# A change to a kernel

A Trainium2 kernel in raw Bass. Each change is traced through the code before it is run; then its result is given, and at the end why.

## The inputs

From the reference program:

~~~python
D_MODEL = 1024
BATCH = 1
SEQ = 256
DEPTH = 1
DEC_BATCH = 8
DEC_SEQ = 1
PAST_LEN = 1024
PAGE_SIZE = 128
D_MIX = D_MODEL
HEAD_DIM = 64
POOL_WIDTH = D_MIX // 4
POOL_WINDOWS = (2, 4, 8, 16)
POOL_GROUP = POOL_WIDTH // len(POOL_WINDOWS)
POOL_BUF = max(POOL_WINDOWS) - 1
MOBA_WIDTH = D_MIX // 2
MOBA_HEADS = MOBA_WIDTH // HEAD_DIM
MOBA_BLOCK = 256
MOBA_TOPK = 3
MOBA_Q_CHUNK = 32
MEM_WIDTH = D_MIX - POOL_WIDTH - MOBA_WIDTH
MEM_HEADS = MEM_WIDTH // HEAD_DIM
MEM_LEN = 256
ROT_DIM = HEAD_DIM // 4
ROPE_THETA = 500000.0
D_FF = 2816
RMS_EPS = 1e-6
IN_COLS = POOL_WIDTH + 3 * MOBA_WIDTH + MEM_WIDTH
kernel_name = "hymba_pool_moba_memxattn_macaron_step"
_drawn_inputs = setup_inputs
def setup_inputs(seed: int = 0) -> dict:
    key = jax.random.key(seed)
    ks = jax.random.split(key, 32)
    n_pages = PAST_LEN // PAGE_SIZE
    n_used = DEC_BATCH * n_pages
    n_phys = n_used + n_used // 4
    f32 = jnp.float32
    def nrm(k, shape, scale=1.0):
        return jax.random.normal(k, shape, f32) * scale
    def gain(k, shape):
        return 1.0 + 0.05 * jax.random.normal(k, shape, f32)
    page_table = jax.random.permutation(ks[8], n_phys)[:n_used].reshape(DEC_BATCH, n_pages).astype(jnp.int32)
    return {
        "x_prompt": nrm(ks[0], (BATCH, SEQ, D_MODEL)),
        "x_sample": nrm(ks[1], (DEC_BATCH, DEC_SEQ, D_MODEL)),
        "mem_prompt": nrm(ks[2], (BATCH, MEM_LEN, D_MODEL)),
        "cache_k": nrm(ks[3], (DEPTH, n_phys, PAGE_SIZE, MOBA_HEADS, HEAD_DIM)),
        "cache_v": nrm(ks[4], (DEPTH, n_phys, PAGE_SIZE, MOBA_HEADS, HEAD_DIM)),
        "cache_mem_k": nrm(ks[5], (DEPTH, DEC_BATCH, MEM_LEN, MEM_HEADS, HEAD_DIM)),
        "cache_mem_v": nrm(ks[6], (DEPTH, DEC_BATCH, MEM_LEN, MEM_HEADS, HEAD_DIM)),
        "state_pool": nrm(ks[7], (DEPTH, DEC_BATCH, POOL_BUF, POOL_WIDTH)),
        "page_table": page_table,
        "ffn1_norm": gain(ks[9], (DEPTH, D_MODEL)),
        "ffn1_w_in": nrm(ks[10], (DEPTH, D_MODEL, 2 * D_FF), D_MODEL ** -0.5),
        "ffn1_w_out": nrm(ks[11], (DEPTH, D_FF, D_MODEL), D_FF ** -0.5),
        "mix_norm": gain(ks[12], (DEPTH, D_MODEL)),
        "w_in": nrm(ks[13], (DEPTH, D_MODEL, IN_COLS), D_MODEL ** -0.5),
        "pool_w": nrm(ks[14], (DEPTH, len(POOL_WINDOWS), POOL_GROUP, POOL_GROUP), POOL_GROUP ** -0.5),
        "pool_scale": 1.0 + 0.1 * jax.random.normal(ks[15], (DEPTH, POOL_WIDTH), f32),
        "q_norm": gain(ks[16], (DEPTH, HEAD_DIM)),
        "k_norm": gain(ks[17], (DEPTH, HEAD_DIM)),
        "mem_norm": gain(ks[18], (DEPTH, D_MODEL)),
        "mem_w_kv": nrm(ks[19], (DEPTH, D_MODEL, 2 * MEM_WIDTH), D_MODEL ** -0.5),
        "mem_q_norm": gain(ks[20], (DEPTH, HEAD_DIM)),
        "mem_k_norm": gain(ks[21], (DEPTH, HEAD_DIM)),
        "w_out": nrm(ks[22], (DEPTH, D_MIX, D_MODEL), D_MIX ** -0.5),
        "ffn2_norm": gain(ks[23], (DEPTH, D_MODEL)),
        "ffn2_w_in": nrm(ks[24], (DEPTH, D_MODEL, 2 * D_FF), D_MODEL ** -0.5),
        "ffn2_w_out": nrm(ks[25], (DEPTH, D_FF, D_MODEL), D_FF ** -0.5),
    }
def setup_inputs(seed=0):
    import zlib
    import numpy as np
    out = dict(_drawn_inputs(seed))
    spreads = {}
    factors = {'q_norm': 8.0, 'mem_q_norm': 8.0, 'ffn2_norm': 3.218}
    for name, (base, spread) in spreads.items():
        noise = np.random.default_rng([zlib.crc32(name.encode()), seed]).standard_normal(out[name].shape)
        drawn = base * np.exp(spread * noise) if base else spread * noise
        out[name] = __import__('jax').numpy.asarray(drawn.astype(out[name].dtype))
    for name, factor in factors.items():
        out[name] = (out[name] * factor).astype(out[name].dtype)
    return out
~~~

## The kernel

This version passes the check below. Parts that the changes do not touch are left out, as marked.

~~~python
from contextlib import ExitStack
import concourse.bass as bass
from concourse import mybir
import numpy as np
F32 = mybir.dt.float32
F32R = mybir.dt.float32r
BF16 = mybir.dt.bfloat16
I32 = mybir.dt.int32
ALU = mybir.AluOpType
ACT = mybir.ActivationFunctionType
AX = mybir.AxisListType
ds = bass.ds
P = 128
D = 1024
KT = D // P
DFF = 2816
HT = DFF // P
NS = 8
NP = 256
N = NS + NP
POOL, MOBA, MEM = 256, 512, 256
HD = 64
MH, CH = MOBA // HD, MEM // HD
PAST, PAGE, BLOCK = 1024, 128, 256
PAGES = PAST // PAGE
# ... lines 26 to 33 left out
RING = 4
U_MEM = 0
U_FFN1 = U_MEM + 4
U_WIN = U_FFN1 + 3 * HT
U_MIX = U_WIN + 16
U_FFN2 = U_MIX + KT
U_END = U_FFN2 + 3 * HT
# ... lines 41 to 46 stand in the diff
KV_STREAM = ([("k", b) for b in range(NS)] + [("mk", 0)] + [("v", b) for b in range(4)] + [("mv", 0)] +
             [("v", b) for b in range(4, NS)])
KV_AT = {kb: n for n, kb in enumerate(KV_STREAM)}
GP_PAGES = 6
def shape_constants():
# ... lines 52 to 55 left out
    pos = np.concatenate([np.arange(NP), np.full(P, PAST)]).astype(np.float32).reshape(3, P)
# ... lines 57 to 82 left out
def layer(nc, a):
    ctx = ExitStack()
    with ctx:
        cursor = [1152]
        def place(name, shape, dt=F32, at=None):
            size = 4 * int(np.prod(shape[1:]))
            if at is None:
                at = cursor[0]
                cursor[0] += -(-size // 64) * 64
            return nc.alloc_sbuf_tensor_at(name, list(shape), dt, offset=at)
        def sem(name):
            return ctx.enter_context(nc.semaphore(name))
        raw = place("raw", [P, RING, 1024])
        w_hi = place("w_hi", [P, RING, 1024], F32R)
        w_lo = place("w_lo", [P, RING, 1024], F32R)
        xT = place("xT", [P, KT, N])
        x_hi = place("x_hi", [P, KT, N], F32R)
        x_lo_at = cursor[0]
        x_lo = place("x_lo", [P, KT, N], F32R)
        rows = place("rows", [32, PAST + 8], at=x_lo_at)
        probT = place("probT", [P, 2, 2 * NP], at=x_lo_at + 4160)
# ... lines 104 to 109 stand in the diff
        rstd = place("rstd", [P, N])
        rot = place("rot", [P, 4, 2, MH * HALF_ROT], at=cursor[0])
        sg = place("sg", [P, 2, N])
        p_cols = place("p_cols", [P, 2, PAGES, 32], at=cursor[0])
        h_tmp = place("h_tmp", [P, 2, N])
# ... lines 115 to 118 left out
        ones = place("ones", [P, P])
        gains = place("gains", [P, 34])
# ... lines 121 to 152 left out
        at = [region]
# ... lines 154 to 160 left out
        memT = over("memT", [P, KT, NP])
        m_hi = over("m_hi", [P, KT, NP], F32R)
        m_lo = over("m_lo", [P, KT, NP], F32R)
        g_rows = over("g_rows", [34, P])
        at[0] = region
        qp = over("qp", [P, 2, 512])
        kp = over("kp", [P, 2, 512])
        vp = over("vp", [P, 2, 512])
        up = over("up", [P, 2, 512])
# ... lines 170 to 173 left out
        qT = over("qT", [P, 4, NP])
        kT = over("kT", [P, 4, NP])
        qmT = over("qmT", [P, 2, NP])
        mkT = over("mkT", [P, 2, NP])
# ... lines 178 to 180 left out
        bank = [banks[:, i, :] for i in range(8)]
# ... lines 182 to 184 left out
        raw_loaded = [sem(f"raw_loaded{i}") for i in range(RING)]
# ... lines 186 to 188 left out
        g_turned, gains_ready = sem("g_turned"), sem("gains_ready")
        m_turned, memT_ready = sem("m_turned"), sem("memT_ready")
        x_turned, res_ready = sem("x_turned"), sem("res_ready")
        sq_ready, ss_ready, root_ready, rstd_ready = sem("sq_ready"), sem("ss_ready"), sem("root_ready"), sem("rstd_ready")
        xn_ready, xhi_ready, xlo_ready = sem("xn_ready"), sem("xhi_ready"), sem("xlo_ready")
# ... lines 194 to 196 left out
        proj_done, proj_evac = sem("proj_done"), sem("proj_evac")
        vec_step = sem("vec_step")
        var_ready, sqh_ready, sd_ready, nrm_ready = sem("var_ready"), sem("sqh_ready"), sem("sd_ready"), sem("nrm_ready")
        qb_psum, qb_ready, gp_done, k_used, v_used = sem("qb_psum"), sem("qb_ready"), sem("gp_done"), sem("k_used"), sem("v_used")
        qk_turned, qkT_ready = sem("qk_turned"), sem("qkT_ready")
# ... lines 202 to 224 left out
        def kv_wait(eng, kind, b):
            n = KV_AT[(kind, b)]
            eng.wait_ge(kv_loaded[n % KV_SLOTS], kv_level(n))
# ... lines 228 to 231 left out
        def y_rows(eng, g):
            eng.wait_ge(y_turned, g + 1)
            if g < 2:
                dst, src = kv[0:NS, 0, g * 512:(g + 1) * 512], bank[g][0:NS, :]
            else:
                dst, src = kv[:, 1, (g - 2) * 512:(g - 1) * 512], bank[g][:, :]
            if eng is act_engine[0]:
                eng.activation(dst, src, ACT.Copy).then_inc(y_ready, 1)
            else:
                eng.tensor_copy(dst, src).then_inc(y_ready, 1)
        act_engine = [None]
        TURN_BANKS = (0, 1, 2, 0, 2, 3)
        PV_ORDER = (0, 2, 1)
        PV_USED = {0: 4, 2: 5, 1: 9}
# ... lines 246 to 256 stand in the diff
            def load_unit(n0, j, i, src):
                n = n0 + j
                if not (isinstance(i, int) and n + 4 * i < RING):
                    sp.wait_ge(lo_ready, 4 * i + n - RING + 1)
                sp.dma_start(raw[:, n % RING, :].rearrange("p (k c) -> p k c", k=src.shape[1]), src)\
                    .then_inc(raw_loaded[n % RING], 16)
            def ffn_in_units(f, lo, hi):
                n0 = (U_FFN1, U_FFN2)[f]
                with sp.Fori(lo, hi) as i:
# ... lines 266 to 279 left out
            def load_kv(n):
                kind, b = KV_STREAM[n]
                if n >= KV_SLOTS:
# ... lines 283 to 285 left out
                    else:
                        sp.wait_ge(v_used, V_ORDER.index(wb if was == "v" else "mem") + 1)
# ... lines 288 to 313 left out
            for dst, name in ((rope, "rope"), (samp, "samp"), (delta, "delta"), (back, "back"), (rank, "rank"),
                              (causal, "causal"), (band, "band")):
                sp.dma_start(dst[:], a[name]).then_inc(c_loaded, 16)
            sp.dma_start(ext[NS:P, :], a["state_pool"][0].rearrange("b j c -> (b j) c")).then_inc(c_loaded, 16)
            sp.wait_ge(const_set, 1)
            for g in range(4):
                lo = HD * (g % 2)
                sp.dma_start(pool_wd[lo:lo + HD, g // 2, lo:lo + HD], a["pool_w"][0, g]).then_inc(poolw_loaded, 16)
            sp.dma_start(a["state_out"][0, :, 0:BUF - 1, :], a["state_pool"][0, :, 1:BUF, :]).then_inc(stored, 16)
            sp.wait_ge(pg_loaded, 16)
            for s, (lo, hi) in enumerate(((0, 5), (5, 8), (8, 11))):
# ... lines 325 to 333 stand in the diff
                    return
                sp.wait_ge(lo_ready, U_WIN + r - RING + 1)
                dst = raw[:, (U_WIN + r) % RING, :].rearrange("p (k c) -> p k c", k=2)
                last = POOL + 3 * MOBA
                sp.dma_start(dst[:, :, 0:256], w_in[:, 2 * j:2 * j + 2, 0:256]).then_inc(raw_loaded[(U_WIN + r) % RING], 16)
                sp.dma_start(dst[:, :, 256:512], w_in[:, 2 * j:2 * j + 2, last:last + 256])\
                    .then_inc(raw_loaded[(U_WIN + r) % RING], 16)
# ... lines 341 to 351 left out
            sp.wait_ge(nrm_ready, 7)
            sp.wait_ge(proj_evac, 12)
            sp.dma_start(a["k_out"][0, 0].rearrange("(t p) h d -> p t (h d)", p=P), kp[:]).then_inc(mid_stored, 16)
# ... lines 355 to 359 left out
            sp.dma_start(a["buf_out"][0, 0], up[P - BUF:P, 1, 0:POOL]).then_inc(mid_stored, 16)
            sp.dma_start(a["ks_out"][0, :, 0].rearrange("b h d -> b (h d)"), ks[:]).then_inc(mid_stored, 16)
            sp.dma_start(a["vs_out"][0, :, 0].rearrange("b h d -> b (h d)"), vs[:]).then_inc(mid_stored, 16)
            sp.dma_start(a["state_out"][0, :, BUF - 1, :], us[:, 0:POOL]).then_inc(mid_stored, 16)
# ... lines 364 to 374 left out
        def _(pool):
            pool.memset(pool_wd[:], 0.0).then_inc(const_set, 1)
# ... lines 377 to 382 stand in the diff
                    slot = kv_wait(pool, "k", b)
                    k_rows = kv[:, slot, 0:GP_PAGES * 512].rearrange("p (t c) -> p t c", c=512)
                    pool.tensor_tensor(k_rows, k_rows, qb[:, b % QB, :].unsqueeze(1).to_broadcast([P, GP_PAGES, 512]),
                                       ALU.mult).then_inc(gp_done, 1)
                else:
                    g = b - NS
                    slot = kv_wait(pool, "mk", 0)
# ... lines 390 to 395 stand in the diff
                n = n0 + j
                act.wait_ge(raw_loaded[n % RING], raw_level(n, i))
                if not (isinstance(i, int) and n + 4 * i < RING):
                    act.wait_ge(w_used, 4 * i + n - RING + 1)
                act.activation(w_hi[:, n % RING, :], raw[:, n % RING, :], ACT.Copy).then_inc(hi_ready, 1)
            def norm_squares(inst, src, cols, order, ready, base):
                if inst:
                    act.wait_ge(xlo_ready, KT * inst)
                for idx, m in enumerate(order):
                    act.wait_ge(ready, base + idx + 1)
                    act.activation(tmp[:, m, 0:cols], src[:, m, :], ACT.Square).then_inc(sq_ready, 1)
            def norm_root(inst, cols, bk):
# ... lines 408 to 417 stand in the diff
            def table(func, k):
                act.activation(dummy[:, k:k + 1], dummy[:, 3:4], func)
            def ffn(f):
# ... lines 421 to 425 left out
                        split(n0 + 3 + 2 * s, 0, i)
                        silu(f, i * 2 + s, s)
# ... lines 428 to 433 stand in the diff
            def head_squares(inst, buf):
                if inst:
                    act.wait_ge(var_ready, inst)
                act.activation(sq_h[0:buf.shape[0], 0:buf.shape[1], 0:buf.shape[2]], buf, ACT.Square).then_inc(sqh_ready, 1)
            def evac(nb_, tts=range(3)):
                for tt in tts:
                    if tt < 2:
                        act.wait_ge(proj_done, 2 * nb_ + tt + 1)
                    else:
                        act.wait_ge(w_used, U_WIN + 4 * nb_ + 4)
                    src = bank[3 * (nb_ % 2) + tt]
                    if tt == 0:
                        act.activation((qs, ks, vs, us)[nb_][:], src[0:NS, :], ACT.Copy).then_inc(proj_evac, 1)
                    else:
                        act.activation((qp, kp, vp, up)[nb_][:, tt - 1, :], src[:, :], ACT.Copy).then_inc(proj_evac, 1)
            def queries(b):
# ... lines 450 to 452 left out
                act.activation(qb[:, b % QB, :], bank[6][:, :], ACT.Copy).then_inc(qb_ready, 1)
# ... lines 454 to 456 left out
            for g in range(4):
                act.wait_ge(m_turned, g + 1)
                act.activation(memT[:, 2 * g:2 * g + 2, :].rearrange("p k c -> p (k c)"), bank[g][:, :], ACT.Copy)\
# ... lines 460 to 484 stand in the diff
            head_squares(0, qs[:].unsqueeze(1))
            split(U_WIN + 4)
            head_sd(0, NS, MH)
            split(U_WIN + 5)
            split(U_WIN + 6)
            queries(0)
            split(U_WIN + 7)
            evac(0, [1, 2])
            queries(1)
            act.wait_ge(proj_evac, 3)
# ... lines 495 to 503 left out
            act.wait_ge(proj_evac, 6)
# ... lines 505 to 511 left out
            split(U_WIN + 14)
            queries(5)
            split(U_WIN + 15)
# ... lines 515 to 519 left out
            head_squares(4, mem_kv[:, :, 0:256])
            head_sd(4, P, 2 * CH)
# ... lines 522 to 540 stand in the diff
                        act.activation(sg[:, pr, :], bank[4 + pr][:, 0:N], ACT.Copy).then_inc(pooled_ready, 1)
                    for pr in range(2):
                        act.wait_ge(pool_psum, pr + 1)
                        act.activation(tmp[:, pr, :], bank[4 + pr][:, 0:N], ACT.Copy, scale=gains[:, 32 + pr:33 + pr])\
                            .then_inc(pool_ready, 1)
                elif what == "HA":
# ... lines 547 to 550 left out
                    for h in range(2):
                        for t in range(2):
                            n = keys_of(k, t)
                            act.activation(prob[:, h, t, 0:n], bank[h][:, t * NP:t * NP + n], ACT.Exp, scale=SCALE,
                                           bias=nb[:, k % 2, h, t:t + 1], accum_out=sm[:, k % 2, h, t:t + 1]).then_inc(exp_done, 1)
                elif what == "HB":
                    act.wait_ge(pT_psum, k + 1)
                    if k:
# ... lines 559 to 564 stand in the diff
                    if k + 2 < NS + 4:
                        queries(k + 2)
                elif what == "SA":
# ... lines 568 to 570 left out
                    if k < 2:
                        act.activation(rows[:, 0:512], bank[4][0:32, :], ACT.Copy).then_inc(rows_ready, 1)
                        act.activation(rows[:, 512:1024], bank[(5, 6)[k]][0:32, :], ACT.Copy).then_inc(rows_ready, 1)
                        act.activation(rows[:, 1024:1025], bank[7][0:32, 256:257], ACT.Copy).then_inc(rows_ready, 1)
                    else:
                        act.activation(rows[:, 0:NP], bank[4][0:32, 0:NP], ACT.Copy).then_inc(rows_ready, 1)
# ... lines 577 to 581 left out
                elif what == "SD":
                    act.wait_ge(p_psum, k + 1)
                    if k < 2:
                        act.activation(p_cols[:, k % 2, :, :].rearrange("p t c -> p (t c)"), bank[4][:, 0:256], ACT.Copy)\
                            .then_inc(pcols_ready, 1)
                        act.activation(p_own8[:, k, :], bank[7][0:NS, 320:352], ACT.Copy).then_inc(pcols_ready, 1)
# ... lines 588 to 590 left out
                elif what == "Y":
                    act.wait_ge(v_used, PV_USED[k])
                    act.activation(y_rows_s[:], bank[5][:, :], ACT.Copy).then_inc(yr_ready, 1)
# ... lines 594 to 596 left out
            for m in range(KT):
                act.activation(x_hi[:, m, :], tmp[:, m, :], ACT.Copy).then_inc(cat_hi, 1)
            table(ACT.Sqrt, 1)
            for r in range(2, KT + 2):
# ... lines 601 to 607 stand in the diff
        @block.vector
        def _(vec):
# ... lines 610 to 614 left out
            def split(n0, j=0, i=0):
                n = n0 + j
# ... lines 617 to 637 stand in the diff
                        vec.wait_ge(out_done, (KT - 1) * inst + idx + 1)
                    else:
                        vec.wait_ge(w_used, last + 1)
                    vec.scalar_tensor_tensor(out=xT[:, m, :], in0=bank[m][:, 0:N], scalar=weight, in1=xT[:, m, :],
                                             op0=ALU.mult, op1=ALU.add).then_inc(res_ready, 1)
# ... lines 643 to 661 left out
            def heads_var(inst, nrows, nt, nh):
                vec.wait_ge(sqh_ready, inst + 1)
                if inst:
                    vec.wait_ge(sd_ready, inst)
# ... lines 666 to 669 left out
            def heads_scale(inst, buf, nt, nh, gain, rope_at):
                nrows = buf.shape[0]
                vec.wait_ge(sd_ready, inst + 1)
                chain(vec.reciprocal(rs_h[0:nrows, 0:nt * nh], sd_h[0:nrows, 0:nt * nh]))
                heads = buf.rearrange("p t (h d) -> p t h d", d=HD)
                for step in range(2):
                    for t in range(nt):
# ... lines 677 to 679 left out
                        if step and rope_at is None and t == nt - 1:
                            one.then_inc(nrm_ready, 1)
# ... lines 682 to 699 left out
                vec.tensor_tensor(x2, r[2], r[3], ALU.add).then_inc(nrm_ready, 1)
            def own_keys(hf):
# ... lines 702 to 706 left out
                vec.tensor_tensor(own_e[:], delta[:, 4 * hf:4 * hf + 4, :], own8[:].unsqueeze(1).to_broadcast([NS, 4, MH]),
                                  ALU.mult).then_inc(own_ready, 1)
            def key_logits(b):
                if b < NS:
                    slot = kv_wait(vec, "k", b)
                    vec.wait_ge(qb_ready, b + 1)
                    part = kv[:, slot, GP_PAGES * 512:PAGES * 512].rearrange("p (t c) -> p t c", c=512)
# ... lines 714 to 718 left out
                    part = kv[:, slot, 0:GP_PAGES * 512].rearrange("p (t h d) -> p t h d", d=HD, h=MH)
                    vec.tensor_reduce(logits[:, 0:GP_PAGES, b, :], part, AX.X, ALU.add).then_inc(k_used, 1)
# ... lines 721 to 729 left out
            vec.tensor_copy(gains[:], bank[4][:, 0:34]).then_inc(gains_ready, 1)
            for m in range(KT):
# ... lines 732 to 745 stand in the diff
            vec.tensor_copy(mem_kv[:, 1, :], bank[5][:, :]).then_inc(gu_free, 1)
            ffn(0)
            for r in range(2):
# ... lines 749 to 755 stand in the diff
            vec.tensor_copy(causal_b[:], causal[:]).then_inc(mask_ready, 1)
            heads_var(0, NS, 1, MH)
            split(U_WIN + 4)
            heads_scale(0, qs[:].unsqueeze(1), 1, MH, 0, 2)
            for r in range(5, 8):
                split(U_WIN + r)
            key_logits(0)
            split(U_WIN + 8)
            heads_var(1, P, 2, MH)
            split(U_WIN + 9)
# ... lines 766 to 778 left out
            split(U_WIN + 14)
            split(U_WIN + 15)
# ... lines 781 to 785 left out
            heads_scale(4, mem_kv[:, :, 0:256], 2, CH, 3, None)
            heads_var(5, NS, 1, CH)
# ... lines 788 to 794 stand in the diff
                    vec.wait_ge(sc_ready, k + 1)
                    if k < MH // 2:
                        vec.tensor_reduce(mx[:, k % 2, :, 0], banks[:, 0:2, 0:P], AX.X, ALU.max).then_inc(vec_step, 1)
                        chained[0] += 1
                        chain(vec.tensor_reduce(mx[:, k % 2, :, 1], banks[:, 0:2, NP:2 * NP], AX.X, ALU.max))
                    else:
                        chain(vec.tensor_reduce(mx[:, k % 2], banks[:, 0:2, :].rearrange("p h (t c) -> p h t c", t=2), AX.X, ALU.max))
                    vec.tensor_scalar(nb[:, k % 2], mx[:, k % 2], -SCALE, None, ALU.mult).then_inc(nb_ready, 1)
                elif what == "HB":
# ... lines 804 to 814 left out
                elif what == "SB":
# ... lines 816 to 830 left out
                    vec.tensor_scalar(stats[:, 15:16], stats[:, 14:15], -SCALE, None, ALU.mult).then_inc(smn_ready, 1)
# ... lines 832 to 844 left out
                elif what == "Y":
                    vec.wait_ge(yr_psum, PV_ORDER.index(k) + 1)
                    for two in range(2):
                        r = slice(HD * two, HD * two + HD)
                        if k < 2:
                            for b4 in range(4):
                                first = b4 * (P + MH) + two
                                some = vec.tensor_copy(tmp[r, 2:6, 4 * k + b4],
                                                       bank[5][r, first:first + 3 * 34 + 1:34])
                        else:
                            for hp in range(2):
                                first = 34 * hp + two
                                some = vec.tensor_copy(tmp[r, 6 + hp, 0:NS], bank[5][r, first:first + 7 * 68 + 1:68])
                        some.then_inc(ys_ready, 1)
            for m in range(KT):
                vec.wait_ge(cat_hi, m + 1)
                vec.tensor_tensor(x_lo[:, m, :], tmp[:, m, :], x_hi[:, m, :].bitcast(F32), ALU.subtract).then_inc(cat_lo, 1)
# ... lines 862 to 868 stand in the diff
            for g in range(0, 6, 2):
                y_rows(vec, g)
        @block.tensor
        def _(pe):
# ... lines 873 to 876 left out
            def weights(slot, c0, c1):
                return w_hi[:, slot, c0:c1], w_lo[:, slot, c0:c1]
            def sum_squares(inst, cols, order, bk):
                for idx, m in enumerate(order):
                    pe.wait_ge(sq_ready, KT * inst + idx + 1)
                    mm = pe.matmul(bank[bk][:, 0:cols], ones[:], tmp[:, m, 0:cols], start=(idx == 0), stop=(idx == KT - 1))
                mm.then_inc(ss_ready, 1)
            def turn(out, in_, k=P):
# ... lines 885 to 900 stand in the diff
                for k in range(2):
                    outer(n0 + k, n0 + k, hidden(k), k == 0, False, f if k == 0 else None,
# ... lines 903 to 909 left out
            def outer(n, unit, x, start, stop, first_of, ready):
                pe.wait_ge(lo_ready, unit + 1)
                ready()
                for idx, m in enumerate(M_ORDER):
                    if first_of is not None and m == 0:
                        pe.wait_ge(gu_free, 2 + HT * (first_of + 1))
                    mm = three(bank[m][:, 0:N], weights(n % RING, m * P, (m + 1) * P), x, start, stop)
                    if stop and idx < KT - 1:
                        mm.then_inc(out_done, 1)
                mm.then_inc(w_used, 1)
            def project(nb_, j, tts=range(3)):
                r = 4 * nb_ + j
                if j == 0 and nb_ >= 2:
                    pe.wait_ge(proj_evac, 3 * (nb_ - 1))
                pe.wait_ge(lo_ready, U_WIN + r + 1)
# ... lines 925 to 937 stand in the diff
                    pe.wait_ge(qb_ready, b)
                if b < NS:
# ... lines 940 to 949 left out
            turn(bank[4][:, 0:34], g_rows[:], 34).then_inc(g_turned, 1)
# ... lines 951 to 957 left out
            for m in range(KT):
                bk = X_BANKS[m]
                if bk < 4:
                    pe.wait_ge(memT_ready, bk + 1)
                if bk == 4:
                    pe.wait_ge(gains_ready, 1)
                turn(bank[bk][:, 0:NS], x_rows[0:NS, 0, m * P:(m + 1) * P], NS)
                for t in range(2):
                    mm = turn(bank[bk][:, NS + t * P:NS + (t + 1) * P], x_rows[:, 1 + t, m * P:(m + 1) * P])
                mm.then_inc(x_turned, 1)
# ... lines 968 to 989 stand in the diff
            for j in range(4):
                project(0, j, [1, 2])
# ... lines 992 to 994 left out
            for nb_ in range(1, 4):
                for j in range(4):
# ... lines 997 to 1021 stand in the diff
                    for g in range(4):
                        out, r = bank[4 + g // 2], slice(HD * (g % 2), HD * (g % 2) + HD)
                        u0, u1 = (up[:, t, g * HD:(g + 1) * HD] for t in range(2))
                        pe.matmul(out[r, NS:NS + P], u0, band[:, g, 0:P], start=True, stop=True)
                        pe.matmul(out[r, NS + P:N], u1, band[:, g, P + EDGE:], start=True, stop=False)
# ... lines 1027 to 1031 left out
                    for pr in range(2):
                        pe.wait_ge(pooled_ready, pr + 1)
                        pe.matmul(bank[4 + pr][:, 0:N], pool_wd[:, pr, :], sg[:, pr, :], start=True, stop=True).then_inc(pool_psum, 1)
                elif what == "HA":
                    if k in (0, MH // 2):
                        pe.wait_ge(qkT_ready, 4 if k == 0 else 6)
# ... lines 1038 to 1043 left out
                    for t in range(2):
# ... lines 1045 to 1049 left out
                        if masked:
                            c0 = t * (NP + P)
# ... lines 1052 to 1054 left out
                elif what == "HB":
# ... lines 1056 to 1059 left out
                    else:
                        pe.wait_ge(qkT_ready, 6)
# ... lines 1062 to 1118 left out
                elif what == "V":
                    if k == 0:
                        pe.wait_ge(rows_ready, 3)
                    if k == "mem":
# ... lines 1123 to 1125 left out
                        for b2 in range(4):
                            for t in range(2):
                                for two in range(2):
                                    for hp in range(2):
                                        part = 32 * (2 * two + hp)
                                        c0 = (2 * b2 + two) * 512 + t * 256 + hp * P
                                        mm = pe.matmul(bank[5][part:part + 32, b2 * P:(b2 + 1) * P], pm_cols[:, t, :],
                                                       kv[:, slot, c0:c0 + P], start=(t == 0), stop=(t == 1))
                    else:
                        half, b4 = k // 4, k % 4
                        pe.wait_ge(pcols_ready, 2 * half + 2)
# ... lines 1137 to 1139 left out
                        for t in range(PAGES + 1):
                            for hp in range(4):
                                out = bank[5][32 * hp:32 * hp + 32, b4 * P:(b4 + 1) * P]
                                if t < PAGES:
                                    c0 = t * 512 + hp * P
# ... lines 1145 to 1158 left out
            pe.wait_ge(res_ready, 4 * KT)
# ... lines 1160 to 1187 left out
~~~

## The check

Each version is built for the chip and then run in the instruction-level simulator with its race detector on. The run must end, and the outputs must be finite and agree with the reference within bounds. A version can fail by a data race, a semaphore race, a deadlock, NaN or inf, wrong values, a read of memory that it has not written, or a refusal by the build. The simulator fills memory that was never written with NaN and refuses most reads of bytes that still belong to an earlier tile.

## Change 1, to the kernel above

~~~diff
--- before.py
+++ after.py
@@ -41,6 +41,7 @@
 LEAD = 2
 X_BANKS = (5, 6, 7, 0, 1, 2, 3, 4)
 M_ORDER = (4, 5, 6, 7, 0, 1, 2, 3)
+J_ORDER = (2, 3, 0, 1)
 KV_SLOTS = 4
 QB = 3
 HELD = 6
@@ -104,6 +105,7 @@
         band = place("band", [P, 4, 2 * P + EDGE])
         tmp = place("tmp", [P, KT, N])
         mem_kv = place("mem_kv", [P, 2, 512])
+        m_tmp = place("m_tmp", [P, KT, NP], at=cursor[0] + 4 * 3 * PAGES * 512)
         kv = place("kv", [P, KV_SLOTS, PAGES * 512])
         y_rows_s = place("y_rows_s", [P, 512], at=cursor[0])
         root = place("root", [P, N])
@@ -246,11 +248,18 @@
         def keys_of(pair, t):
             return P if pair < MH // 2 and t == 0 else NP
         def steps(eng):
-            yield from [("XQ", 0), ("L", 6), ("HA", 0), ("POOL", 0), ("XM", 0), ("SA", 0), ("L", 7), ("SB", 0), ("SC", 0),
-                        ("HA", 1), ("HB", 0), ("L", 8), ("SD", 0), ("L", 9), ("V", 0), ("HA", 2), ("L", 10), ("L", 11),
-                        ("HB", 1), ("V", 1), ("SA", 1), ("SB", 1), ("HA", 3), ("SC", 1), ("HB", 2), ("V", 2), ("SD", 1),
-                        ("SA", 2), ("SB", 2), ("HA", 4), ("SC", 2), ("HB", 3), ("V", 3), ("Y", 0), ("SD", 2), ("HA", 5),
-                        ("HB", 4), ("V", "mem"), ("Y", 2), ("HB", 5), ("V", 4), ("V", 5), ("V", 6), ("V", 7), ("Y", 1)]
+            for what, k in [("L", 6), ("R", 0), ("POOL", 0), ("XM", 0), ("SA", 0), ("L", 7), ("SB", 0), ("L", 8), ("SC", 0),
+                            ("L", 9), ("R", 1), ("L", 10), ("L", 11), ("SD", 0), ("V", 0), ("R", 2), ("V", 1), ("SA", 1),
+                            ("SB", 1), ("R", 3), ("SC", 1), ("V", 2), ("SD", 1), ("SA", 2), ("SB", 2), ("R", 4), ("SC", 2),
+                            ("V", 3), ("Y", 0), ("SD", 2), ("R", 5), ("V", "mem"), ("Y", 2), ("R", 6), ("V", 4), ("V", 5),
+                            ("V", 6), ("V", 7), ("Y", 1)]:
+                if what != "R":
+                    yield what, k
+                    continue
+                for part in {"tensor": ("HA", "HB"), "vector": ("HB", "HA"), "scalar": ("HB", "HA", "HX")}[eng]:
+                    p = k if part == "HA" else k - 1
+                    if 0 <= p < 6:
+                        yield part, p
         block = ctx.enter_context(nc.Block())
         @block.sync
         def _(sp):
@@ -325,9 +334,10 @@
                 ffn_in_units(0, lo, hi)
                 load_kv(s)
             ffn_out_units(0)
+            sp.wait_ge(xlo_ready, KT)
             load_kv(3)
             def load_projection(r):
-                j = r % 4
+                j = J_ORDER[r % 4]
                 if r < 12:
                     c0 = POOL + MOBA * (r // 4)
                     load_unit(U_WIN, r, 0, w_in[:, 2 * j:2 * j + 2, c0:c0 + 512])
@@ -377,6 +387,14 @@
             pool.memset(ones[:], 1.0).then_inc(const_set, 1)
             pool.memset(eps_col[:], EPS).then_inc(const_set, 1)
             pool.memset(dummy[:], 1.0).then_inc(const_set, 1)
+            def norm_lo(inst, src, hi, lo, cols, order):
+                for idx, m in enumerate(order):
+                    pool.wait_ge(xhi_ready, KT * inst + idx + 1)
+                    pool.tensor_tensor(lo[:, m, :], src[:, m, 0:cols], hi[:, m, :].bitcast(F32), ALU.subtract)\
+                        .then_inc(xlo_ready, 1)
+            norm_lo(0, m_tmp, m_hi, m_lo, NP, range(KT))
+            norm_lo(1, tmp, x_hi, x_lo, N, range(KT))
+            norm_lo(2, tmp, x_hi, x_lo, N, M_ORDER)
             for b in range(NS + 4):
                 pool.wait_ge(qb_ready, b + 1)
                 if b < NS:
@@ -390,6 +408,7 @@
                     m_keys = kv[:, slot, g * 1024:(g + 1) * 1024].rearrange("p (b t c) -> p b t c", b=2, t=2)
                     q_two = qb[:, b % QB, :].rearrange("p (b c) -> p b c", b=2).unsqueeze(2).to_broadcast([P, 2, 2, 256])
                     pool.tensor_tensor(m_keys, m_keys, q_two, ALU.mult).then_inc(gp_done, 1)
+            norm_lo(3, tmp, x_hi, x_lo, N, M_ORDER)
         @block.scalar
         def _(act):
             def split(n0, j=0, i=0):
@@ -408,10 +427,10 @@
                 act.wait_ge(ss_ready, inst + 1)
                 act.activation(root[:, 0:cols], bank[bk][:, 0:cols], ACT.Sqrt, bias=eps_col[:, 0:1],
                                scale=1.0 / D).then_inc(root_ready, 1)
-            def norm_hi(inst, dst, cols, order):
+            def norm_hi(inst, dst, src, cols, order):
                 for idx, m in enumerate(order):
                     act.wait_ge(xn_ready, KT * inst + idx + 1)
-                    act.activation(dst[:, m, :], tmp[:, m, 0:cols], ACT.Copy).then_inc(xhi_ready, 1)
+                    act.activation(dst[:, m, :], src[:, m, 0:cols], ACT.Copy).then_inc(xhi_ready, 1)
             def silu(f, c, s):
                 act.wait_ge(w_used, (U_FFN1, U_FFN2)[f] + 2 * c + 2)
                 act.activation(sg[:, s, :], bank[2 * s][:, 0:N], ACT.Silu).then_inc(silu_ready, 1)
@@ -428,6 +447,13 @@
                 with act.Fori(0, 5) as i:
                     for j in range(4):
                         split(n0 + 2 * HT + LEAD, j, i)
+            def turned(groups):
+                for g in groups:
+                    dst = (qT, qT, kT, kT, qmT, mkT)[g]
+                    act.wait_ge(qk_turned, g + 1)
+                    half = 2 * (g % 2) if g < 4 else 0
+                    act.activation(dst[:, half:half + 2, :].rearrange("p k c -> p (k c)"), bank[TURN_BANKS[g]][:, :],
+                                   ACT.Copy).then_inc(qkT_ready, 1)
             def head_sd(inst, nrows, width):
                 act.wait_ge(var_ready, inst + 1)
                 act.activation(sd_h[0:nrows, 0:width], var_h[0:nrows, 0:width], ACT.Sqrt).then_inc(sd_ready, 1)
@@ -460,25 +486,24 @@
                     .then_inc(memT_ready, 1)
             for k in range(KT):
                 act.wait_ge(memT_ready, k // 2 + 1)
-                act.activation(tmp[:, k, 0:NP], memT[:, k, :], ACT.Square).then_inc(sq_ready, 1)
+                act.activation(m_tmp[:, k, :], memT[:, k, :], ACT.Square).then_inc(sq_ready, 1)
             split(0)
+            norm_root(0, NP, 6)
+            norm_hi(0, m_hi, m_tmp, NP, range(KT))
             split(1)
-            norm_root(0, NP, 6)
-            norm_hi(0, m_hi, NP, range(KT))
+            norm_squares(1, xT, N, range(KT), res_ready, 0)
             split(2)
-            split(3)
-            norm_squares(1, xT, N, range(KT), res_ready, 0)
             norm_root(1, N, 7)
-            norm_hi(1, x_hi, N, range(KT))
-            split(4)
-            split(5)
+            norm_hi(1, x_hi, tmp, N, range(KT))
+            for r in range(3, 6):
+                split(r)
             ffn(0)
             table(ACT.Sqrt, 1)
             for r in range(3):
                 split(U_WIN + r)
             norm_squares(2, xT, N, M_ORDER, res_ready, KT)
             norm_root(2, N, 4)
-            norm_hi(2, x_hi, N, M_ORDER)
+            norm_hi(2, x_hi, tmp, N, M_ORDER)
             split(U_WIN + 3)
             evac(0, [0])
             act.wait_ge(proj_evac, 1)
@@ -522,19 +547,15 @@
             evac(3)
             act.wait_ge(proj_evac, 12)
             head_squares(5, us[:, 256:512].unsqueeze(1))
+            turned(range(4))
             act.activation(ext[0:NS, :], us[:, 0:POOL], ACT.Copy).then_inc(ext_ready, 1)
             head_sd(5, NS, CH)
             head_squares(6, up[:, :, 256:512])
             head_sd(6, P, 2 * CH)
             table(ACT.Exp, 2)
-            for what, k in steps(act):
-                if what in ("XQ", "XM"):
-                    for g in range(4) if what == "XQ" else (4, 5):
-                        dst = (qT, qT, kT, kT, qmT, mkT)[g]
-                        act.wait_ge(qk_turned, g + 1)
-                        half = 2 * (g % 2) if g < 4 else 0
-                        act.activation(dst[:, half:half + 2, :].rearrange("p k c -> p (k c)"), bank[TURN_BANKS[g]][:, :],
-                                       ACT.Copy).then_inc(qkT_ready, 1)
+            for what, k in steps("scalar"):
+                if what == "XM":
+                    turned((4, 5))
                 elif what == "POOL":
                     for pr in range(2):
                         act.wait_ge(pooled_psum, pr + 1)
@@ -559,6 +580,7 @@
                         act.wait_ge(pv_done, k)
                     n = 3 * P if k < MH // 2 else 4 * P
                     act.activation(probT[:, :, 0:n], banks[:, 2:4, 0:n], ACT.Copy).then_inc(probT_ready, 1)
+                elif what == "HX":
                     act.wait_ge(pv_done, k + 1)
                     act.activation(tmp[:, 2 + k, NS:N], bank[7][:, 0:NP], ACT.Copy).then_inc(head_ready, 1)
                 elif what == "L":
@@ -601,7 +623,7 @@
                 split(U_MIX + r)
             norm_squares(3, xT, N, M_ORDER, res_ready, 2 * KT)
             norm_root(3, N, 4)
-            norm_hi(3, x_hi, N, M_ORDER)
+            norm_hi(3, x_hi, tmp, N, M_ORDER)
             ffn(1)
             for g in range(1, 6, 2):
                 y_rows(act, g)
@@ -617,21 +639,13 @@
                 vec.wait_ge(hi_ready, 4 * i + n + 1)
                 vec.tensor_tensor(w_lo[:, n % RING, :], raw[:, n % RING, :], w_hi[:, n % RING, :].bitcast(F32),
                                   ALU.subtract).then_inc(lo_ready, 1)
-            def norm(inst, src, g0, hi, lo, cols, order):
+            def norm(inst, src, g0, dst, cols, order):
                 vec.wait_ge(root_ready, inst + 1)
                 vec.reciprocal(rstd[:, 0:cols], root[:, 0:cols]).then_inc(rstd_ready, 1)
                 vec.wait_ge(rstd_ready, inst + 1)
-                order = list(order)
-                for idx in range(KT + 1):
-                    if idx < KT:
-                        m = order[idx]
-                        vec.scalar_tensor_tensor(out=tmp[:, m, 0:cols], in0=src[:, m, :], scalar=gains[:, g0 + m:g0 + m + 1],
-                                                 in1=rstd[:, 0:cols], op0=ALU.mult, op1=ALU.mult).then_inc(xn_ready, 1)
-                    if idx >= 1:
-                        m = order[idx - 1]
-                        vec.wait_ge(xhi_ready, KT * inst + idx)
-                        vec.tensor_tensor(lo[:, m, :], tmp[:, m, 0:cols], hi[:, m, :].bitcast(F32), ALU.subtract)\
-                            .then_inc(xlo_ready, 1)
+                for m in order:
+                    vec.scalar_tensor_tensor(out=dst[:, m, 0:cols], in0=src[:, m, :], scalar=gains[:, g0 + m:g0 + m + 1],
+                                             in1=rstd[:, 0:cols], op0=ALU.mult, op1=ALU.mult).then_inc(xn_ready, 1)
             def residual(inst, last, weight):
                 for idx, m in enumerate(M_ORDER):
                     if idx < KT - 1:
@@ -732,14 +746,14 @@
                 vec.wait_ge(x_turned, m + 1)
                 vec.tensor_copy(xT[:, m, :], bank[X_BANKS[m]][:, 0:N]).then_inc(res_ready, 1)
             split(0)
+            vec.wait_ge(gains_ready, 1)
+            norm(0, memT, 16, m_tmp, NP, range(KT))
             split(1)
-            vec.wait_ge(gains_ready, 1)
-            norm(0, memT, 16, m_hi, m_lo, NP, range(KT))
             split(2)
-            split(3)
-            norm(1, xT, 0, x_hi, x_lo, N, range(KT))
-            split(4)
-            split(5)
+            vec.wait_ge(xhi_ready, KT)
+            norm(1, xT, 0, tmp, N, range(KT))
+            for r in range(3, 6):
+                split(r)
             vec.wait_ge(kvm_done, 1)
             vec.tensor_copy(mem_kv[:, 0, :], bank[4][:, :]).then_inc(gu_free, 1)
             vec.wait_ge(w_used, 4)
@@ -749,7 +763,7 @@
                 split(U_WIN + r)
             residual(0, U_WIN - 1, 0.5)
             split(U_WIN + 2)
-            norm(2, xT, 8, x_hi, x_lo, N, M_ORDER)
+            norm(2, xT, 8, tmp, N, M_ORDER)
             split(U_WIN + 3)
             vec.wait_ge(c_loaded, 16 * 12)
             vec.tensor_copy(ident_b[:], ident[:]).then_inc(mask_ready, 1)
@@ -788,7 +802,7 @@
             heads_scale(5, us[:, 256:512].unsqueeze(1), 1, CH, 2, None)
             heads_var(6, P, 2, CH)
             heads_scale(6, up[:, :, 256:512], 2, CH, 2, None)
-            for what, k in steps(vec):
+            for what, k in steps("vector"):
                 if what == "L":
                     key_logits(k)
                 elif what == "HA":
@@ -862,7 +876,7 @@
             for r in range(2, KT + 2):
                 split(U_MIX + r)
             residual(1, U_FFN2 - 1, 1.0)
-            norm(3, xT, 24, x_hi, x_lo, N, M_ORDER)
+            norm(3, xT, 24, tmp, N, M_ORDER)
             vec.wait_ge(mid_stored, 16 * MID_STORES)
             ffn(1)
             residual(2, U_END - 1, 0.5)
@@ -885,16 +899,18 @@
                 return pe.transpose(out, in_, ident[0:k, 0:k])
             def ffn(f):
                 n0, inst = (U_FFN1, U_FFN2)[f], (1, 3)[f]
-                pe.wait_ge(xlo_ready, KT * (inst + 1))
+                order = list((range(KT), M_ORDER)[f])
                 with pe.Fori(0, HT // 2) as i:
                     for s in range(2):
                         pe.wait_ge(gu_free, i * 2 + (s + HT * f + 1))
                         for half in range(2):
                             j = 2 * s + half
                             pe.wait_ge(lo_ready, i * 4 + (n0 + j + 1))
-                            for k in range(KT):
+                            for idx, k in enumerate(order):
+                                if j == 0:
+                                    pe.wait_ge(xlo_ready, KT * inst + idx + 1)
                                 mm = three(bank[j][:, 0:N], weights((n0 + j) % RING, k * P, (k + 1) * P),
-                                           (x_hi[:, k, :], x_lo[:, k, :]), k == 0, k == KT - 1)
+                                           (x_hi[:, k, :], x_lo[:, k, :]), idx == 0, idx == KT - 1)
                             mm.then_inc(w_used, 1)
                 n0 += 2 * HT
                 hidden = lambda k: tuple(h[:, ds(k, 1), :].rearrange("p a n -> p (a n)") for h in (h_hi, h_lo))
@@ -925,13 +941,32 @@
                 for tt in tts:
                     c0 = (0, NS, NS + P)[tt]
                     for kk in range(2):
-                        k = 2 * j + kk
+                        k = 2 * J_ORDER[j] + kk
+                        if nb_ == 0 and tt == 0:
+                            pe.wait_ge(xlo_ready, 2 * KT + 2 * j + kk + 1)
                         mm = three(bank[3 * (nb_ % 2) + tt][:, :], (x_hi[:, k, c0:c0 + P], x_lo[:, k, c0:c0 + P]),
-                                   weights((U_WIN + r) % RING, kk * 512, kk * 512 + 512), k == 0, k == KT - 1)
+                                   weights((U_WIN + r) % RING, kk * 512, kk * 512 + 512), j + kk == 0, j + kk == 4)
                     if j == 3 and tt < 2:
                         mm.then_inc(proj_done, 1)
                 if 2 in tts:
                     mm.then_inc(w_used, 1)
+            def turns(groups):
+                pe.wait_ge(nrm_ready, 4 if groups[0] == 0 else 7)
+                for g in groups:
+                    if g == 0:
+                        pe.wait_ge(proj_evac, 9)
+                    if g == 3:
+                        pe.wait_ge(qkT_ready, 1)
+                    if g == 4:
+                        pe.wait_ge(qkT_ready, 3)
+                    if g == 5:
+                        pe.wait_ge(proj_evac, 12)
+                    src, c0 = ((qp, 0), (qp, 256), (kp, 0), (kp, 256), (up, 256), (mem_kv, 0))[g]
+                    for hh in range(2):
+                        for t in range(2):
+                            mm = turn(bank[TURN_BANKS[g]][:, hh * NP + t * P:hh * NP + (t + 1) * P],
+                                      src[:, t, c0 + hh * P:c0 + (hh + 1) * P])
+                    mm.then_inc(qk_turned, 1)
             def queries(b):
                 pe.wait_ge(nrm_ready, 1 if b < NS else 6)
                 if b:
@@ -968,22 +1003,22 @@
             pe.wait_ge(const_set, 4)
             pe.wait_ge(res_ready, KT)
             sum_squares(0, NP, range(KT), 6)
-            pe.wait_ge(xlo_ready, KT)
             for j in range(4):
                 pe.wait_ge(lo_ready, j + 1)
                 for t in range(2):
                     for kk in range(2):
                         k = 2 * j + kk
+                        if t == 0:
+                            pe.wait_ge(xlo_ready, k + 1)
                         mm = three(bank[4 + t][:, :], (m_hi[:, k, t * P:(t + 1) * P], m_lo[:, k, t * P:(t + 1) * P]),
                                    weights(j, kk * 512, kk * 512 + 512), k == 0, k == KT - 1)
                     if j == 3 and t == 0:
                         mm.then_inc(kvm_done, 1)
                 mm.then_inc(w_used, 1)
-                if j == 1:
+                if j == 0:
                     sum_squares(1, N, range(KT), 7)
             ffn(0)
             sum_squares(2, N, M_ORDER, 4)
-            pe.wait_ge(xlo_ready, 3 * KT)
             pe.wait_ge(c_loaded, 16 * 12)
             for j in range(4):
                 project(0, j, [0])
@@ -997,25 +1032,11 @@
                     project(nb_, j)
                     if j in (0, 2):
                         queries(2 * nb_ + j // 2)
+            turns((0, 1, 2, 3))
             pairs_done = own_turned = own_back = 0
-            for what, k in steps(pe):
-                if what in ("XQ", "XM"):
-                    pe.wait_ge(nrm_ready, 4 if what == "XQ" else 7)
-                    if what == "XQ":
-                        pe.wait_ge(proj_evac, 9)
-                    for g in range(4) if what == "XQ" else (4, 5):
-                        src, c0 = ((qp, 0), (qp, 256), (kp, 0), (kp, 256), (up, 256), (mem_kv, 0))[g]
-                        if g == 3:
-                            pe.wait_ge(qkT_ready, 1)
-                        if g == 5:
-                            pe.wait_ge(proj_evac, 12)
-                        if g == 4:
-                            pe.wait_ge(qkT_ready, 3)
-                        for hh in range(2):
-                            for t in range(2):
-                                mm = turn(bank[TURN_BANKS[g]][:, hh * NP + t * P:hh * NP + (t + 1) * P],
-                                          src[:, t, c0 + hh * P:c0 + (hh + 1) * P])
-                        mm.then_inc(qk_turned, 1)
+            for what, k in steps("tensor"):
+                if what == "XM":
+                    turns((4, 5))
                 elif what == "POOL":
                     pe.wait_ge(proj_evac, 12)
                     pe.wait_ge(ext_ready, 1)
~~~

### Trace

1. Hunks in order.
- `J_ORDER = (2, 3, 0, 1)`: a new projection order.
- `m_tmp`, [P, 8, 256] F32, at `cursor[0] + 4 * 3 * PAGES * 512` just before `kv`, so it overlays kv slot 3.
- `steps`: "HA"/"HB" become "R" rounds with a part order per engine, plus "HX"; "XQ" is gone.
- sync: `sp.wait_ge(xlo_ready, KT)` before `load_kv(3)`; J_ORDER in the loads.
- gpsimd: `norm_lo` takes the lo subtraction over from vector (xhi_ready, xlo_ready).
- scalar: `norm_hi` gains `src`; `turned` is new; the memory squares go to `m_tmp`; splits are reordered; HX evacuates bank 7.
- vector: `norm` loses its lo half; instance 0 writes `m_tmp`; `vec.wait_ge(xhi_ready, KT)` is added.
- tensor: xlo_ready waits per tile, M_ORDER in ffn(1), J_ORDER in `project`, new `turns`, `sum_squares(1)` moved to j == 0.

2. Placement of `m_tmp`. A kv slot holds 8·512·4 = 16384 bytes and slot 3 starts 49152 bytes into `kv`. `m_tmp` needs 8·256·4 = 8192 bytes, so it fits inside slot 3. Can `load_kv(3)` overwrite it too early? The load waits for xlo_ready 8, which is the eight subtractions of `norm_lo(0, m_tmp, ...)`. Each of those waits on xhi_ready, hence on scalar's read. All readers named in the diff are finished by then.

3. J_ORDER. At r % 4 = 0 the load takes weight tiles 4 and 5 (j = 2), and `project` uses `k = 2 * J_ORDER[j] + kk` = 4, 5. The last trip, j = 3, uses k = 2, 3. The wait `2 * KT + 2 * j + kk + 1` runs from 17 to 24, and instance 2 is produced in M_ORDER 4, 5, 6, 7, 0, 1, 2, 3, the same order. Start is j + kk == 0 and stop is j + kk == 4, which is only j = 3, kk = 1. This closes.

4. gpsimd `norm_lo`. Its operands are SBUF only (`tmp`, `x_hi`, `x_lo`, `m_tmp`, `m_hi`, `m_lo`), so the rule that GpSimd cannot touch PSUM is kept. xhi_ready counts 1..8, 9..16, 17..24 and 25..32 match scalar's order, with M_ORDER for instances 2 and 3. Instance 3 follows the key products, while scalar starts instance 3 only after the steps, so the queue order agrees.

5. Early schedule: can it deadlock? Scalar runs squares 0, split 0, root 0, hi 0, split 1, squares 1, split 2, root 1, hi 1. Vector runs split 0, norm 0, split 1, split 2, norm 1. Tensor runs sum 0, j = 0 (lo_ready 1, xlo_ready 1 and 2), then sum 1. Squares 1 wait for xlo_ready 8, which gpsimd supplies without tensor. Scalar's split(4) needs w_used 1 from j = 0. No cycle appears.

6. `rstd` and `root` reuse. `norm(1)` rewrites `rstd`; `vec.wait_ge(xhi_ready, KT)` implies that the eight instance 0 products reading it have completed. `norm_root(1)` rewrites `root` after scalar has seen xn_ready 8, which follows the reciprocal. Both are ordered.

7. Memory norm data path: who now produces what the first sum of squares reads? The writer is now
`act.activation(m_tmp[:, k, :], memT[:, k, :], ACT.Square).then_inc(sq_ready, 1)`.
The consumer is tensor's `sum_squares(0, NP, range(KT), 6)`, an unchanged context line. Its body is printed in the kernel and lies in no hunk:
`mm = pe.matmul(bank[bk][:, 0:cols], ones[:], tmp[:, m, 0:cols], ...)`.
With idx = 0 it waits for sq_ready 1, which is the increment of the write to `m_tmp[:, 0, :]`, then reads `tmp[:, 0, 0:256]`. At idx = 7 it waits for sq_ready 8 and reads `tmp[:, 7, 0:256]`. The semaphore counts fit, but the buffer is the wrong one.

8. Might `tmp` have been written by then anyway? The printed writers of `tmp` are `norm_squares` (first call instance 1), vector's `norm` from instance 1 on, and the later pool, HX and Y steps. Scalar's `norm_squares(1)` sits after `norm_root(0, NP, 6)`, which waits for ss_ready 1, the increment that ends this very `sum_squares(0)`. So the first printed write to `tmp` comes after the read on every schedule. Before the change the Square wrote `tmp[:, k, 0:NP]`, and that was the source.

9. Might another tensor alias `tmp`'s bytes? `band`, `tmp`, `mem_kv`, `m_tmp`, `kv` stand consecutively in the diff, `tmp` is placed at the running cursor, and no start address is saved there as `x_lo_at` is for `x_lo`. `m_tmp` is at a kv offset, not on `tmp`. The omitted lines that place `x_rows` and the memory rows cannot be seen; nothing printed puts them on `tmp`. Even if stale input rows stood there, the sum would be of unrelated numbers and the memory keys would be wrong.

10. Is the bad read also a race? Scalar's later write to `tmp` is held behind ss_ready 1, so it is ordered after the read. The overwrite of `m_tmp` by `norm(0)` is behind root_ready 1, which follows ss_ready 1, which follows sq_ready 8. No race is found here.

11. Consequence. Never-written SBUF holds NaN in the simulator. Ones times those bytes puts NaN into bank 6, then into `root`, `rstd`, `m_tmp`, `m_hi`, `m_lo` and the memory keys and values.

12. Remaining places.
- ffn: start and stop go by idx, and the xlo_ready waits are at most 16 for f = 0 and 32 for f = 1, the totals produced, so they close.
- `turns((0, 1, 2, 3))` waits for nrm_ready 4 and proj_evac 9; group 3 reuses bank 0 after qkT_ready 1; group 4 reuses bank 2 after qkT_ready 3. These close.
- R rounds: tensor does HA k then HB k−1, while scalar does HB k−1, HA k, HX k−1. HX waits for pv_done k and the next HB also waits for it, so `probT` is safe. Reuse of bank 7 between HX and the following steps depends on omitted lines, so nothing rests on it.

13. Weighing. The read in step 7 is certain on every schedule and occurs near the start, before any attention step. The forecast is that the version fails because the first sum of squares reads `tmp` before anything has written it, with NaN as the visible symptom downstream. The Bank 7 question is only possible and comes far later.

Verdict before the run: it reads memory that it has not written, or goes out of bounds (chance of passing: 4 in 100).

### Result

The version read memory that it had not written, or went out of bounds.

~~~text
RuntimeError: Attempt to read data for sbuf tensor tmp_58 (id: 15) accessed memory that's uninitialized
~~~

## Trying a fix

Step 7 found it: the unwritten `tmp_58` (id 15) in the message is `tmp`, read by `sum_squares(0, NP, range(KT), 6)` although the changed Square line fills `m_tmp`. The shared matmul must take `m_tmp` for instance 0; restoring `tmp` there would undo the overlay.

~~~diff
--- before.py
+++ after.py
@@ -894,5 +894,6 @@
                 for idx, m in enumerate(order):
                     pe.wait_ge(sq_ready, KT * inst + idx + 1)
-                    mm = pe.matmul(bank[bk][:, 0:cols], ones[:], tmp[:, m, 0:cols], start=(idx == 0), stop=(idx == KT - 1))
+                    squares = tmp if inst else m_tmp
+                    mm = pe.matmul(bank[bk][:, 0:cols], ones[:], squares[:, m, 0:cols], start=(idx == 0), stop=(idx == KT - 1))
                 mm.then_inc(ss_ready, 1)
             def turn(out, in_, k=P):
~~~

Each instance 0 matmul now reads the `m_tmp` tile whose Square raised the `sq_ready` it waits for. `norm(0)` overwrites those tiles only after `ss_ready` 1 and `root_ready` 1, and `load_kv(3)` follows `xlo_ready` 8, so the new read is ordered. Instances 1 to 3 keep `tmp`, and no count or space changes. The remaining risk is a tensor placed on slot 3 by left-out lines, or a later fault in the reordered rounds. Chance of passing: 82 in 100.

The patched version passed the check.

The run confirms that the patched version builds, ends and gives values within the bounds in the simulator; it was not run on a chip. The patch cures the fault: the memory's sum of squares now reads the squares themselves. It adds no wait and gives up no part of the change. The risk of another tensor on slot 3 did not show in this run. The try's "must" and "would undo the overlay" go too far: with only the Square put back in `tmp`, the read would also be of written bytes, and `norm(0)`, `norm_hi(0)` and `norm_lo(0)` would still use `m_tmp`.

## Why change 1 failed

The deciding rule, that in the simulator most reads, this matmul's among them, need their bytes written first, comes from the message; which bytes, from the code.

Before the change the Square and the sum named the same buffer, so the semaphore between them announced exactly what was read. The change renamed the writer's side alone. The count still ordered the two engines, but it no longer said anything about the bytes read.

A chip would be harmed too (not run): the code shows the memory's norm being computed from bytes that are not its squares.

The trace in hindsight. The trace's forecast of a failure was right. Step 7 decided it, by setting the write beside the unchanged read; step 8 showed that no printed write could come first.

Step 13 is false in "with NaN as the visible symptom downstream": the simulator raised an error at the read itself, and no NaN was reported. Step 11 has the same fault, "puts NaN into bank 6": the run ended at the read. Step 5 is too wide in "which gpsimd supplies without tensor": `xlo_ready` 8 rests on `ss_ready` 1, which ends tensor's first sum. That sum comes before tensor's waits on `xlo_ready`, so no cycle follows.

The result settles the doubt of step 9: bytes of `tmp` counted as uninitialised at that read. The bank 7 doubt of step 12 rested on left-out lines; the failing run stopped earlier, and the patched version keeps those steps and passes the check.

To carry over. When a change moves an intermediate to a new buffer, find every reader of that intermediate, those in unchanged helper functions included, and check that each names the buffer that was written for it. Where a helper and its semaphore serve several instances, as `sum_squares` and `sq_ready` do here, check each instance by itself.
